# A change to a kernel

A Trainium2 kernel in Tile. Each change is traced through the code before it is run; then its result is given, and at the end why.

## The inputs

From the reference program:

~~~python
D_MODEL = 2048
BATCH = 1
SEQ = 1024
DEPTH = 1
ATT_HEADS = 16
ATT_KV_HEADS = 2
ATT_HEAD_DIM = 64
ATT_GROUP = ATT_HEADS // ATT_KV_HEADS
ATT_WIDTH = ATT_HEADS * ATT_HEAD_DIM
ATT_KV_WIDTH = ATT_KV_HEADS * ATT_HEAD_DIM
WINDOW = 128
BLOCK = 128
ROPE_THETA = 10000.0
GLA_HEADS = 4
GLA_WIDTH = D_MODEL // 2
GLA_KEY_WIDTH = GLA_WIDTH // 2
GLA_DK = GLA_KEY_WIDTH // GLA_HEADS
GLA_DV = GLA_WIDTH // GLA_HEADS
GLA_RANK = 16
GLA_NORMALIZER = 16.0
GLA_CHUNK = 16
MIX_WIDTH = ATT_WIDTH + GLA_WIDTH
SPLIT_SIZES = (ATT_WIDTH, ATT_KV_WIDTH, ATT_KV_WIDTH, ATT_WIDTH,
               GLA_KEY_WIDTH, GLA_KEY_WIDTH, GLA_WIDTH, GLA_WIDTH, GLA_RANK)
IN_WIDTH = sum(SPLIT_SIZES)
DN_ALPHA = (2.0 * DEPTH) ** 0.25
DN_BETA = (8.0 * DEPTH) ** -0.25
LN_EPS = 1e-5
RMS_EPS = 1e-5
kernel_name = "hymba_swa_sink_gla_deepnorm"
_first_inputs = setup_inputs
_narrow_inputs = setup_inputs
~~~

The reference program's inputs, by name, type and shape:

~~~text
x: float32 [1, 1024, 2048]
w_in: float32 [1, 2048, 5392]
w_gk_up: float32 [1, 16, 512]
b_gk: float32 [1, 512]
attn_sinks: float32 [1, 16]
gla_norm_w: float32 [1, 256]
w_out: float32 [1, 2048, 2048]
ln_g: float32 [1, 2048]
ln_b: float32 [1, 2048]
~~~

## The kernel

This version passes the check below. Parts that the changes do not touch are left out, as marked.

~~~python
import numpy as np
from contextlib import ExitStack
import concourse.bass as bass
from concourse import mybir
from concourse._compat import with_exitstack
F32 = mybir.dt.float32
F32R = mybir.dt.float32r
I32 = mybir.dt.int32
AF = mybir.ActivationFunctionType
ALU = mybir.AluOpType
AX = mybir.AxisListType
PSUM = bass.MemoryType.PSUM
DRAM = bass.MemoryType.DRAM
P = 128
S = 1024
D = 2048
T = 512
NB = 4
KT = 16
HA = 16
NH = 4
RANK = 16
ALPHA = 2.0 ** 0.25
NEG = -1e30
LN_EPS = 1e-5
RMS_EPS = 1e-5
E_QA, E_KA, E_VA, E_ZA, E_QG, E_KG, E_ZG = 0, 8, 9, 10, 18, 22, 26
C_ID, C_MQ, C_MK, C_MC, C_LV = 0, 128, 256, 384, 512
LEVELS = [0, 1, 2, 4, 8, 16]
C_DUP = C_LV + 32 * len(LEVELS)
C_N = C_DUP + 1
ORDER = [
    "K V q0 k0 v0 a0 z0 a1 z1 g0 h0 a2 z2 q1 k1 v1 a3 z3 g1 h1 a4 z4 q2 k2 v2 a5 z5 g2 h2 a6 z6 q3 k3 v3 a7 z7 g3 h3",
    "K V q0 k0 v0 a0 z0 a1 z1 g0 h0 a2 z2 q1 k1 v1 a3 z3 g1 h1 a4 z4 q2 k2 v2 a5 z5 g2 h2 a6 z6 q3 k3 v3 a7 z7 g3 h3",
]
def constants():
    c = np.zeros((P, C_N), np.float32)
    i = np.arange(P)
    c[:, C_ID:C_ID + P] = np.eye(P)
    c[:, C_MQ:C_MQ + P] = i[None, :] > i[:, None]
    c[:, C_MK:C_MK + P] = i[:, None] > i[None, :]
    c[:, C_MC:C_MC + P] = i[:, None] <= i[None, :]
    j, q = (i % 32)[:, None], np.arange(32)[None, :]
    for n, h in enumerate(LEVELS):
        if h == 0:
            m = j == q
        else:
            m = (j // (2 * h) == q // (2 * h)) & (j % (2 * h) < h) & (q % (2 * h) >= h)
        c[:, C_LV + 32 * n:C_LV + 32 * n + 32] = m
    c[:, C_DUP] = -1.0 * (i % 32 >= RANK)
    return c
def rope_tables():
    half = 32
    inv = np.float32(1.0) / (np.float32(10000.0) ** (np.arange(half, dtype=np.float32) * np.float32(2.0) / np.float32(64)))
    ang = np.arange(S, dtype=np.float32)[None, :] * inv.astype(np.float32)[:, None]
    cos, sin = np.cos(ang).astype(np.float32), np.sin(ang).astype(np.float32)
    return np.tile(cos, (4, 1)), np.concatenate([-sin, sin, -sin, sin], 0)
@with_exitstack
def build(ctx: ExitStack, tc, xT, xr, w_e, w_v, w_gk, w_up, b_gk, cos_d, sin_d, cst_d, sinks, wn_d, w_out, g_d, b_d, out):
    nc = tc.nc
    V, A, G, PE, SP = nc.vector, nc.scalar, nc.gpsimd, nc.tensor, nc.sync
    raw_p = ctx.enter_context(tc.tile_pool(name="raw", bufs=4))
    w_p = ctx.enter_context(tc.tile_pool(name="wsp", bufs=8))
    x_p = ctx.enter_context(tc.tile_pool(name="xsp", bufs=16))
    dr_p = ctx.enter_context(tc.tile_pool(name="ydram", bufs=1, space=DRAM))
    mm = ctx.enter_context(tc.tile_pool(name="mm", bufs=3, space=PSUM))
    side = ExitStack()
    cp = side.enter_context(tc.tile_pool(name="cp", bufs=1))
    ap = side.enter_context(tc.tile_pool(name="ap", bufs=1))
    so = side.enter_context(tc.tile_pool(name="so", bufs=1, space=PSUM))
    sd = side.enter_context(tc.tile_pool(name="sd", bufs=3, space=PSUM))
    x0 = ExitStack()
    x0_p = x0.enter_context(tc.tile_pool(name="x0", bufs=8))
    def load(src, pool=None, pieces=1, ahead=2000):
        r = (pool or raw_p).tile([P, 2, 512], F32, name="raw", tag="raw")
        v = src.rearrange("p (u c) -> p u c", u=2)
        with tc.high_priority(ahead):
            for i in range(pieces):
                u = slice(2 * i // pieces, 2 * (i + 1) // pieces)
                ins = SP.dma_start(r[:, u], v[:, u])
                if ahead == 0:
                    tc.keep_in_program_order(ins)
        return [r[:, 0], r[:, 1]]
    def split(src, pool, tag):
        hi = pool.tile([P, 512], F32R, name=tag + "h", tag=tag + "h")
        lo = pool.tile([P, 512], F32R, name=tag + "l", tag=tag + "l")
        with tc.high_priority():
            A.copy(hi, src)
            V.tensor_tensor(lo, src, hi.bitcast(F32), ALU.subtract)
        return hi, lo
    def load_split(src, pool, tag, ahead=2000):
        out = []
        for i in range(src.shape[-1] // 1024):
            out += [split(u, pool, tag) for u in load(src[:, 1024 * i:1024 * i + 1024], ahead=ahead)]
        return out
    cst = cp.tile([P, C_N], F32, name="cst")
    ident = cst[:, C_ID:C_ID + P]
    wuph = cp.tile([P, 512], F32R, name="wuph")
    wupl = cp.tile([P, 512], F32R, name="wupl")
    bgk = cp.tile([P, NH], F32, name="bgk")
    sink = cp.tile([P, HA], F32, name="sink")
    wn = cp.tile([P, 2], F32, name="wn")
    nsink = cp.tile([P, HA], F32, name="nsink")
    wnh = cp.tile([P, 2], F32, name="wnh")
    neg = cp.tile([P, P], F32, name="neg")
    one = cp.tile([P, 1], F32, name="one")
    mhalf = cp.tile([P, 2], F32, name="mhalf")
    def load_consts():
        wup = x0_p.tile([P, 512], F32, name="wup", bufs=1)
        for t, src in ((cst, cst_d), (wup, w_up), (bgk, b_gk), (sink, sinks), (wn, wn_d)):
            tc.keep_in_program_order(SP.dma_start(t, src))
        V.tensor_scalar(nsink, sink, -1.0, None, ALU.mult)
        V.tensor_scalar(wnh, wn, 0.5, None, ALU.mult)
        A.copy(wuph, wup)
        V.tensor_tensor(wupl, wup, wuph.bitcast(F32), ALU.subtract)
        G.memset(neg, NEG)
        G.memset(one, 1.0)
        G.memset(mhalf, -0.5)
    kh = [cp.tile([P, 640], F32R, name=f"kh{g}") for g in range(2)]
    kl = [cp.tile([P, 640], F32R, name=f"kl{g}") for g in range(2)]
    vt = cp.tile([P, 5, P], F32, name="vt")
    st = [cp.tile([P, 256], F32, name=f"state{h}") for h in range(NH)]
    acc_a = cp.tile([P, NB, 32], F32, name="acc_a")
    G.memset(acc_a, 0.0)
    ah = cp.tile([P, NB, P], F32R, name="ah")
    G.tensor_copy(ah, acc_a.rearrange('p c i -> p (c i)').unsqueeze(1).to_broadcast([P, NB, P]))
    al = cp.tile([P, NB, P], F32R, name="al")
    G.tensor_copy(al, acc_a.rearrange('p c i -> p (c i)').unsqueeze(1).to_broadcast([P, NB, P]))
    td = [dr_p.tile([P, 16, 4, 256], F32, name=f"td{f}") for f in range(2)]
    ys_d = dr_p.tile([P, 8 * T], F32, name="ysum")
    yd = [[dr_p.tile([P, 4 * T], F32, name=f"yd{H}_{q}") for q in range(4)] for H in range(2)]
    def main_f(ws, xs):
        accs = [mm.tile([P, T], F32, name="acc", tag="mm") for _ in ws]
        for k in range(KT):
            xh, xl = xs[k]
            c = slice((k % 4) * P, (k % 4) * P + P)
            for acc, w in zip(accs, ws):
                wh, wl = w[k // 4]
                PE.matmul(acc, wh[:, c], xh, start=(k == 0), stop=False)
                PE.matmul(acc, wh[:, c], xl, start=False, stop=False)
                PE.matmul(acc, wl[:, c], xh, start=False, stop=(k == KT - 1))
        return accs
    def main_v(w, xs):
        acc = [mm.tile([P, 2, 256], F32, name="accv", tag="mm") for _ in range(2)]
        for k in range(KT):
            wh, wl = w[k // 2]
            c = slice((k % 2) * 256, (k % 2) * 256 + 256)
            xh, xl = xs[k]
            for tb in range(NB):
                o = acc[tb // 2][:, tb % 2]
                t = slice(tb * P, tb * P + P)
                PE.matmul(o, xh[:, t], wh[:, c], start=(k == 0 and tb % 2 == 0), stop=False, skip_group_check=True)
                PE.matmul(o, xh[:, t], wl[:, c], start=False, stop=False, skip_group_check=True)
                PE.matmul(o, xl[:, t], wh[:, c], start=False, stop=(k == KT - 1), skip_group_check=True)
        return acc
    def silu2(acc, pool, tag, bufs):
        t = pool.tile([P, T], F32, name=tag, tag=tag, bufs=bufs)
        A.activation(t, acc, AF.Tanh, scale=0.5)
        V.scalar_tensor_tensor(t, t, 1.0, acc, ALU.add, ALU.mult)
        return t
    def rope(acc, tabs):
        cos, sin = tabs
        q = ap.tile([P, T], F32, name="rq", tag="rq")
        A.copy(q, acc)
        sw = ap.tile([P, T], F32, name="rs", tag="rs")
        for a in range(4):
            b = a ^ 1
            SP.dma_start(sw[32 * a:32 * a + 32], q[32 * b:32 * b + 32])
        V.tensor_tensor(q, q, cos, ALU.mult)
        G.tensor_tensor(sw, sw, sin, ALU.mult)
        V.tensor_tensor(q, q, sw, ALU.add)
        return q
    def keys(acc, tabs, H):
        r = rope(acc, tabs)
        for g in range(2):
            a, b = slice(64 * g, 64 * g + 64), slice(64 * (1 - g), 64 * (1 - g) + 64)
            if H:
                for t in (kh[g], kl[g]):
                    V.tensor_copy(t[:, 0:P], t[:, T:T + P].bitcast(F32))
            A.copy(kh[g][a, P:], r[a])
            A.copy(kh[g][b, P:], r[a])
            V.tensor_tensor(kl[g][a, P:], r[a], kh[g][a, P:].bitcast(F32), ALU.subtract)
            V.tensor_tensor(kl[g][b, P:], r[a], kh[g][a, P:].bitcast(F32), ALU.subtract)
    def values(acc, H):
        v = ap.tile([P, T], F32, name="va", tag="rq")
        A.copy(v, acc)
        if H:
            V.tensor_copy(vt[:, 0], vt[:, NB])
        pt = sd.tile([P, NB, P], F32, name="vtp", tag="sd")
        for n in range(NB):
            PE.transpose(pt[:, n], v[:, n * P:n * P + P], ident)
        A.copy(vt[:, 1:], pt)
    def attention(t, acc, tabs, H):
        g = t // 4
        r = rope(acc, tabs)
        qs = []
        for u in range(2):
            q = ap.tile([P, T], F32R, name=f"qs{u}", tag=f"qs{u}")
# ... lines 199 to 204 left out
        po = so.tile([P, T], F32, name="po", tag="po")
        pms = []
        for u in range(2):
            hd = 2 * t + u
            s = ap.tile([P, NB, P], F32, name="s", tag=f"s{u}")
            for pb in range(2):
                ps = sd.tile([P, 2, 256], F32, name="ps", tag="sd")
# ... lines 212 to 226 left out
            nm = ap.tile([P, NB], F32, name="nm", tag="nm", bufs=2)
            es = ap.tile([P, NB], F32, name="es", tag="es", bufs=2)
            sm = ap.tile([P, NB], F32, name="sm", tag="sm", bufs=2)
# ... lines 230 to 237 left out
            pt = sd.tile([P, NB, P], F32, name="pt", tag="sd")
            for n in range(NB):
                PE.transpose(pt[:, n], s[:, n], ident)
            pm = ap.tile([P, NB, 2, P], F32, name="pm", tag=f"pm{u}")
# ... lines 242 to 254 left out
    def store_y(y, H, f):
        SP.dma_start(yd[H][f // 4][:, (f % 4) * T:(f % 4 + 1) * T], y)
    def attention_out(t, po, acc, H):
        sz = silu2(acc, ap, "sza", 1)
        V.scalar_tensor_tensor(sz, po, 0.5, sz, ALU.mult, ALU.mult)
        store_y(sz, H, t)
    def low_rank(acc, wgk, k, r):
        u = k % 4
        PE.matmul(acc[32 * u:32 * u + 32], wgk[:, 32 * k:32 * k + 32], r, start=(k < 4), stop=(k >= 12), tile_position=(0, 32 * u), skip_group_check=True)
    def diag(t, h, nb):
        return bass.AP(t.tensor, t.offset, [list(t.ap[0]), [2 * h, nb], [T + h, 2], [1, h]])
    def planes(t, h, nb):
        return bass.AP(t.tensor, t.offset, [list(t.ap[0]), [2 * h, nb], [h, 2], [1, h]])
    def totals(t, h, nb):
        return bass.AP(t.tensor, t.offset + T + 2 * h - 1, [list(t.ap[0]), [2 * h, nb], [-h, 2], [0, h]])
    def decays(hd, lr):
        dd = gp.tile([P, 2, T], F32, name="dd", tag="dd")
        G.memset(dd[:, 0], 0.0)
        ps = sd.tile([P, T], F32, name="gk", tag="sd")
        PE.matmul(ps, wuph[:, hd * P:hd * P + P], lr, start=True, stop=False)
        PE.matmul(ps, wupl[:, hd * P:hd * P + P], lr, start=False, stop=True)
        e = gp.tile([P, T], F32, name="ge", tag="w", bufs=4)
        A.activation(e, ps, AF.Abs, bias=bgk[:, hd:hd + 1])
        A.activation(e, e, AF.Exp, scale=-1.0)
        A.activation(e, e, AF.Ln, bias=one)
        V.tensor_scalar(dd[:, 1], ps, bgk[:, hd:hd + 1], 0.0, ALU.add, ALU.min)
        G.tensor_tensor(dd[:, 1], dd[:, 1], e, ALU.subtract)
        return dd
    def level_operand(kq, dd, h):
        nb = T // (2 * h)
        w = gp.tile([P, T], F32, name="w", tag="w", bufs=4)
        A.activation(planes(w, h, nb), diag(dd, h, nb), AF.Exp, scale=1.0 / 16.0)
        V.tensor_tensor(planes(w, h, nb), diag(kq, h, nb), planes(w, h, nb), ALU.mult)
        V.tensor_tensor(diag(dd, h, nb), diag(dd, h, nb), totals(dd, h, nb), ALU.add)
        return w
    def level_products(kq, w, h):
        left, right = (kq[:, 0], kq[:, 1]) if h == 0 else (w, w)
        m = max(h, 32)
        ps = sd.tile([P, NB, m], F32, name="pa", tag="sd")
# ... lines 294 to 313 left out
    NEAR, FAR = [1, 2, 4, 8], [16, 32, 64]
    def gla_near(kq, ws):
        for h in [0] + NEAR:
            level_products(kq, ws.get(h), h)
    def gla_far(kq, dd, ws):
# ... lines 319 to 324 left out
        A.activation(dd, dd, AF.Exp, scale=1.0 / 16.0)
        V.tensor_tensor(kq, kq, dd, ALU.mult)
        qd = parts_of(kq[:, 1], "qd", [P, T], "w")
        pt = sd.tile([P, NB, P], F32, name="pk", tag="sd")
# ... lines 329 to 331 left out
    def parts_of(src, name, shape, tag=None):
        hi = gp.tile(shape, F32R, name=name + "h", tag=tag or name + "h", bufs=4 if tag else 1)
        lo = gp.tile(shape, F32R, name=name + "l", tag=tag or name + "l", bufs=4 if tag else 1)
        A.copy(hi, src)
        V.tensor_tensor(lo, src, hi.bitcast(F32), ALU.subtract)
        return hi, lo
    def product3(out, left, right, start, stop):
        (lh, ll), (rh, rl) = left, right
        return [PE.matmul(out, lh, rh, start=start, stop=False, skip_group_check=True),
                PE.matmul(out, lh, rl, start=False, stop=False, skip_group_check=True),
                PE.matmul(out, ll, rh, start=False, stop=stop, skip_group_check=True)]
    def gla_pairs(hd, v, dd, kd, qd, H):
        if H:
            sp = parts_of(st[hd], "sp", [P, 256])
        for pr in range(2):
            on = gp.tile([P, 2, 256], F32, name="on", tag="on", bufs=2)
            po = so.tile([P, 2, 256], F32, name="pg", tag="pg")
            ss = gp.tile([P, 2], F32, name="ss", tag="ss", bufs=2)
            for i in range(2):
                c = 2 * pr + i
                first, last = H == 0 and c == 0, H == 1 and c == NB - 1
                t = slice(c * P, c * P + P)
                vc = [x[:, c] for x in v]
                a = product3(po[:, i], (ah[:, c], al[:, c]), vc, i == 0, first)
                if i == 0:
                    head = a.pop(0)
                if not first:
                    a += product3(po[:, i], [x[:, t] for x in qd], sp, False, True)
                for x in a:
                    order(x, head)
                if not last:
                    pk = sd.tile([P, 256], F32, name="pkv", tag="sd")
                    product3(pk, [x[:, c] for x in kd], vc, True, True)
                    if first:
                        V.tensor_copy(st[hd], pk)
                    else:
                        V.scalar_tensor_tensor(st[hd], st[hd], dd[:, 1, c * P + P - 1:c * P + P], pk, ALU.mult, ALU.add)
                    if c < NB - 1:
                        sp = parts_of(st[hd], "sp", [P, 256])
                A.activation(on[:, i], po[:, i], AF.Square, accum_out=ss[:, i:i + 1])
            rs = rsqrt(gp, ss, 256.0, RMS_EPS, 2)
            for i in range(2):
                V.tensor_scalar(on[:, i], po[:, i], rs[:, i:i + 1], None, ALU.mult)
            yield pr, on
    def order(ins, head):
        with_dep = mybir.DependencyInfo(mybir.DependencyClass.NoSync, mybir.DependencyReason.DATA)
        tc.add_manual_dep(ins.ins, head.ins.name, with_dep, reason="after the bank's first")
        return ins
    def rsqrt(pool, ss, count, eps, n):
        v = pool.tile([P, n], F32, name="rv", tag="rv", bufs=2)
        r = pool.tile([P, n], F32, name="rr", tag="rr", bufs=2)
        q = pool.tile([P, n], F32, name="rt", tag="rt", bufs=2)
        V.tensor_scalar(v, ss, 1.0 / count, eps, ALU.mult, ALU.add)
        G.tensor_tensor(r, v, mh_of(n), ALU.pow)
        V.tensor_tensor(q, r, r, ALU.mult)
        V.tensor_tensor(q, q, v, ALU.mult)
        V.tensor_scalar(q, q, -0.5, 1.5, ALU.mult, ALU.add)
        V.tensor_tensor(r, r, q, ALU.mult)
        return r
    mh = [mhalf]
    def mh_of(n):
        return mh[0][:, :n]
    def gla_out(hd, gen, sz, H):
        for pr, on in gen:
            pt = sd.tile([P, 2, 2, P], F32, name="po", tag="sd")
            for u in range(2):
                for i in range(2):
                    PE.transpose(pt[:, u, i], on[:, i, u * P:u * P + P], ident)
            for u in range(2):
                c = slice(2 * pr * P, 2 * pr * P + 2 * P)
                z = sz[u][:, c].rearrange("p (i q) -> p i q", i=2)
                V.scalar_tensor_tensor(z, pt[:, u], wnh[:, u:u + 1], z, ALU.mult, ALU.mult)
        for u in range(2):
            store_y(sz[u], H, 8 + 2 * hd + u)
    class Job:
        def __init__(self, src, H, kind, evac=None, later=()):
            self.src, self.H, self.kind, self.evac, self.later = src, H, kind, evac, later
    jobs = []
    ctxs = [dict(), dict()]
    def e_job(H, e, evac=None, later=()):
        jobs.append(Job([w_e[e]], H, "f", evac, later))
    def half_jobs(H):
        c = ctxs[H]
        def qa(t):
            def evac(acc):
                c["acc", t] = acc
            def later():
                c["po", t] = attention(t, c.pop(("acc", t)), c["tabs"], H)
            e_job(H, E_QA + t, evac, (None, later))
        def za(t):
            e_job(H, E_ZA + t, lambda acc: attention_out(t, c.pop(("po", t)), acc, H))
        def q_job(hd):
            def evac(acc):
                c["kq", hd] = gp.tile([P, 2, T], F32, name="kq", tag="kq")
                A.mul(c["kq", hd][:, 1], acc, 128.0 ** -0.5)
            e_job(H, E_QG + hd, evac)
        def k_job(hd):
            def evac(acc):
                A.copy(c["kq", hd][:, 0], acc)
                c["dd", hd] = decays(hd, c["lr"])
                c["ws", hd] = {h: level_operand(c["kq", hd], c["dd", hd], h) for h in NEAR}
            e_job(H, E_KG + hd, evac)
        def v_job(hd):
            def evac(acc):
                v = c["v", hd] = [gp.tile([P, NB, 256], F32R, name=f"vg{i}", tag=f"vg{i}") for i in range(2)]
                for i in range(2):
                    o = slice(2 * i, 2 * i + 2)
                    A.copy(v[0][:, o], acc[i])
                    V.tensor_tensor(v[1][:, o], acc[i], v[0][:, o].bitcast(F32), ALU.subtract)
            def near():
                gla_near(c["kq", hd], c["ws", hd])
                c["ws", hd] = {h: level_operand(c["kq", hd], c["dd", hd], h) for h in FAR}
            def far():
                kd, qd = gla_far(c["kq", hd], c["dd", hd], c["ws", hd])
                c["pairs", hd] = gla_pairs(hd, c["v", hd], c["dd", hd], kd, qd, H)
            def pair():
                c.setdefault(("on", hd), []).append(next(c["pairs", hd]))
            jobs.append(Job([w_v[hd][:, :2048], w_v[hd][:, 2048:]], H, "v", evac, (near, far, pair, pair)))
        def zg(hd, u):
            def evac(acc):
                c["sz", hd, u] = silu2(acc, gp, f"szg{u}", 1)
            def later():
                gla_out(hd, c["on", hd], [c["sz", hd, 0], c["sz", hd, 1]], H)
            e_job(H, E_ZG + 2 * hd + u, evac, (None, later) if u else ())
        def ka():
            e_job(H, E_KA, lambda acc: keys(acc, c["tabs"], H))
        def va():
            e_job(H, E_VA, lambda acc: values(acc, H))
        make = {"K": ka, "V": va, "q": q_job, "k": k_job, "v": v_job, "g": lambda hd: zg(hd, 0), "h": lambda hd: zg(hd, 1), "a": qa, "z": za}
        for j in ORDER[H].split():
            make[j[0]](*map(int, j[1:]))
    def load_tabs(H):
        cos = ap.tile([P, T], F32, name="cos", tag="cos")
        sin = ap.tile([P, T], F32, name="sin", tag="sin")
        SP.dma_start(cos, cos_d[:, H * T:(H + 1) * T])
        SP.dma_start(sin, sin_d[:, H * T:(H + 1) * T])
        ctxs[H]["tabs"] = (cos, sin)
    def new_lr(H):
        ctxs[H]["x"] = []
        ctxs[H]["lracc"] = mm.tile([P, T], F32, name="lracc", tag="mm")
    def evac_lr(H):
        acc = ctxs[H].pop("lracc")
        lr = cp.tile([P, T], F32R, name="lr", tag="lr")
        A.copy(lr, acc)
        V.scalar_tensor_tensor(lr, lr.bitcast(F32), cst[:, C_DUP:C_DUP + 1], acc, ALU.mult, ALU.add)
        ctxs[H]["lr"] = lr
    half_jobs(0)
    n0 = len(jobs)
    half_jobs(1)
    n = len(jobs)
    paired = {0, n0 - 2, n0, n - 2}
    parts = {}
    def load_first(srcs):
        rs = [(p or raw_p).tile([P, 2, 512], F32, name="raw", tag="raw") for p in (x0_p, None, None)]
        for u in range(2):
            for r, src in zip(rs, srcs):
                tc.keep_in_program_order(SP.dma_start(r[:, u], src[:, 512 * u:512 * u + 512]))
        return [[r[:, 0], r[:, 1]] for r in rs]
    def begin(H, i):
        c = ctxs[H]
        new_lr(H)
        parts[i], parts[i + 1] = [], []
        xr = []
        if H:
            with tc.high_priority(2000):
                c["wgk"] = cp.tile([P, KT * 32], F32, name="wgk", tag="lr")
                SP.dma_start(c["wgk"], w_gk)
        for q in range(4):
            for j in range(2):
                src = xT[H, q][:, 1024 * j:1024 * j + 1024]
                if H:
                    xr += load(src)
                elif q or j:
                    xr += load(src, x0_p, 1, 0)
                if j == 0 and q % 2 == 0:
                    ws = [jobs[i + n].src[0][:, 512 * q:512 * q + 1024] for n in range(2)]
                    if H or q:
                        wr = [load(w, ahead=2000 * H) for w in ws]
                    else:
                        xr, *wr = load_first([src] + ws)
            for n in range(2):
                parts[i + n].append(split(wr[n][q % 2], w_p, "w"))
            for k in range(4 * q, 4 * q + 4):
                if H:
                    with tc.high_priority():
                        low_rank(c["lracc"], c["wgk"], k, xr[k])
                c["x"].append(split(xr[k], x_p, "x"))
            if H == 0 and q == 1:
                c["wgk"] = cp.tile([P, KT * 32], F32, name="wgk", tag="lr")
                tc.keep_in_program_order(SP.dma_start(c["wgk"], w_gk))
        if H == 0:
            parts[2] = load_split(jobs[2].src[0], w_p, "w", 0)
            load_consts()
        load_tabs(H)
        return xr
    def weight_sums(n):
        f, k, u = n // 16, n % 16 // 2, n % 2
        c = slice((k % 4) * 512 + u * 256, (k % 4) * 512 + u * 256 + 256)
        r = raw_p.tile([P, 4, 256], F32, name="raw", tag="raw")
        b11, b12, b21, b22 = r[:, 0], r[:, 1], r[:, 2], r[:, 3]
        for t, (eg, q) in ((b11, (f, 0)), (b12, (2 + f, 0)), (b21, (f, 2)), (b22, (2 + f, 2))):
            SP.dma_start(t, w_out[eg, q + k // 4][:, c])
        G.tensor_tensor(b11, b12, b11, ALU.subtract)
        G.tensor_tensor(b12, b22, b12, ALU.subtract)
        G.tensor_tensor(b22, b22, b11, ALU.subtract)
        G.tensor_tensor(b21, b21, b22, ALU.subtract)
        SP.dma_start(td[f][:, n % 16], r)
    def get(i):
        if i not in parts:
            parts[i] = [w for src in jobs[i].src for w in load_split(src, w_p, "w")]
        return parts.pop(i)
    pending = []
    def run_later():
        due = [f for n, f in pending if n == 0]
        pending[:] = [(n - 1, f) for n, f in pending if n > 0]
        for f in due:
            f()
    i = 0
    while i < n:
        H = jobs[i].H
        if i in (0, n0):
            xr0 = begin(H, i)
        group = [i, i + 1] if i in paired else [i]
        ws = [get(j) for j in group]
        if jobs[i].kind == "v":
            accs = [main_v(ws[0], ctxs[H]["x"])]
        else:
            accs = main_f(ws, ctxs[H]["x"])
        if i == 0:
            for k in range(KT):
                low_rank(ctxs[0]["lracc"], ctxs[0]["wgk"], k, xr0[k])
        if i in (0, n0):
            evac_lr(H)
        if i == 0:
            x0.close()
            gp = side.enter_context(tc.tile_pool(name="gp", bufs=1, reuse_waits="tile"))
        run_later()
        for j, acc in zip(group, accs):
            if jobs[j].evac:
                jobs[j].evac(acc)
            for at, f in enumerate(jobs[j].later):
                if f and at == 0:
                    f()
                elif f:
                    pending.append((at - 1, f))
        if i > 5 and i % 2 == 0 and i // 2 - 3 < 32:
            weight_sums(i // 2 - 3)
        i += len(group)
    while pending:
        run_later()
    side.close()
    op = ctx.enter_context(tc.tile_pool(name="op", bufs=5, space=PSUM, reuse_waits="tile"))
    lp = ctx.enter_context(tc.tile_pool(name="lp", bufs=1, reuse_waits="tile"))
    r_p = ctx.enter_context(tc.tile_pool(name="res", bufs=2, reuse_waits="tile"))
    pre = [lp.tile([P, D], F32, name=f"pre{tb}") for tb in range(2 * NB)]
    stats = [lp.tile([P, 4, 6], F32, name=f"stats{tb}") for tb in range(2 * NB)]
    gb = lp.tile([P, D], F32, name="gb")
    bb = lp.tile([P, D], F32, name="bb")
    eps = lp.tile([P, 1], F32, name="eps")
    G.memset(eps, LN_EPS)
    def y_raw(h, g, k, tag):
        r = x_p.tile([P, T], F32, name="yr", tag=tag)
        with tc.high_priority(2000):
            SP.dma_start(r, yd[h][2 * g + k // 4][:, (k % 4) * T:(k % 4 + 1) * T])
        return r
    def y_part(i, k):
        at = {1: "00", 2: "01", 3: "01", 4: "11", 5: "10", 6: "10", 7: "00"}[i]
        a = y_raw(int(at[0]), int(at[1]), k, "xh")
        kept = ys_d[:, k * T:k * T + T]
        if i == 3:
            b = x_p.tile([P, T], F32, name="yr", tag="xl")
            with tc.high_priority(2000):
                SP.dma_start(b, kept)
            G.tensor_tensor(a, a, b, ALU.subtract)
        more = {5: ((1, 1, 1),), 6: ((1, 1, 1), (0, 0, -1)), 7: ((1, 0, -1),)}
        for n, (h, g, sign) in enumerate(more.get(i, ())):
            b = y_raw(h, g, k, "xl" if n % 2 == 0 else "xh")
            G.tensor_tensor(a, a, b, ALU.add if sign > 0 else ALU.subtract)
        if i == 6:
            A.dma_start(kept, a)
        return split(a, x_p, "x")
    def w_part(i, fp, q, pool, tag):
        r = raw_p.tile([P, 2, 512], F32, name="raw", tag="raw")
        with tc.high_priority(2000):
            if i in (1, 2, 3):
                eg, w = {1: (fp, 0), 2: (fp, 2), 3: (2 + fp, 2)}[i]
                src = w_out[eg, w + q // 2][:, (q % 2) * 1024:(q % 2) * 1024 + 1024]
                SP.dma_start(r, src.rearrange("p (u c) -> p u c", u=2))
            else:
                j = {5: 0, 7: 1, 4: 2, 6: 3}[i]
                SP.dma_start(r.rearrange("p u (h c) -> p (u h) c", h=2), td[fp][:, 4 * q:4 * q + 4, j])
        return [split(r[:, u], pool, tag) for u in range(2)]
    def product(acc, y, w, t, k, first, last):
        (yh, yl), (wh, wl) = y, w
        c = slice(t * P, t * P + P)
        PE.matmul(acc, yh[:, c], wh, start=(first and k == 0), stop=False, skip_group_check=True)
        PE.matmul(acc, yh[:, c], wl, start=False, stop=False, skip_group_check=True)
        PE.matmul(acc, yl[:, c], wh, start=False, stop=(last and k == 7), skip_group_check=True)
    def norm(tb, tail):
        z, r0 = pre[tb], tb * P
        mv = lp.tile([P, 2], F32, name="mv", tag="mv", bufs=2)
        V.bn_aggr(mv, stats[tb])
        v = lp.tile([P, 1], F32, name="rv", tag="rv", bufs=2)
        q = lp.tile([P, 1], F32, name="rt", tag="rt", bufs=2)
        rs = lp.tile([P, 1], F32, name="rr", tag="rr", bufs=2)
# ... lines 637 to 651 left out
    late = []
    def stat(tb, eg):
        V.bn_stats(stats[tb][:, eg], pre[tb][:, eg * 512:eg * 512 + 512])
    def residual(tb):
        r = r_p.tile([P, 1024], F32, name="res", tag="res")
        SP.dma_start(r, xr[tb * P:tb * P + P, 1024:])
        V.scalar_tensor_tensor(pre[tb][:, 1024:], r, ALPHA, pre[tb][:, 1024:], ALU.mult, ALU.add)
    FIRST, LAST = (1, 5), (4, 3)
# ... lines 660 to 680 left out
    accs = {}
    count = 0
    def banks(n):
        nonlocal count
        out = []
        for _ in range(n):
            pool, tag = (mm, "mm") if count % 8 < 3 else (op, "op")
            out.append(pool.tile([P, 512], F32, name="acco", tag=tag))
            count += 1
        return out
    seq = (1, 6, 7, 4, 5, 3, 2)
    ys = {(seq[0], k): y_part(seq[0], k) for k in range(2)}
    for n, i in enumerate(seq[:-1]):
# ... lines 694 to 703 left out
        for fp in range(2):
            if i in FIRST:
                accs[fp] = banks(NB)
            for k in range(8):
                if k % 2 == 0:
                    ws = w_part(i, fp, k // 2, w_p, "w")
                    for k2 in (k, k + 1):
                        if fp == 1:
                            ys[seq[n + 1], k2] = y_part(seq[n + 1], k2)
                        elif (i, k2) not in ys:
                            ys[i, k2] = y_part(i, k2)
                for t in range(NB):
                    product(accs[fp][t], ys[i, k], ws[k % 2], t, k, i in FIRST, i in LAST)
                if i == 3 and fp == 0 and k % 2:
                    norm(NB + k // 2, False)
            for t in range(NB):
                collect(i, fp, t, accs[fp][t])
    ws = []
    for q in range(4):
        ws += list(zip(w_part(2, 0, q, w_p, "w"), w_part(2, 1, q, x_p, "x")))
    for f in late:
        f()
    for ts in ((0, 1), (2,), (3,)):
        acc = {(t, fp): a for t in ts for fp, a in zip(range(2), banks(2))}
        whole = len(ts) == 1
        if not whole:
            for k in range(8):
                for t, fp in acc:
                    product(acc[t, fp], ys[2, k], ws[k][fp], t, k, True, True)
        for t in ts:
            for fp in range(2):
                if whole:
                    for k in range(8):
                        product(acc[t, fp], ys[2, k], ws[k][fp], t, k, True, True)
                collect(2, fp, t, acc[t, fp])
            norm(t, t == NB - 1)
def layouts(x, w_in, w_gk_up, b_gk, attn_sinks, gla_norm_w, w_out, ln_g, ln_b):
    f = lambda a: np.ascontiguousarray(np.asarray(a, np.float32))
    x, w = np.asarray(x)[0], np.asarray(w_in)[0]
    a = {}
    a["xT"] = f(x.reshape(2, T, 4, 4, P).transpose(0, 2, 4, 3, 1).reshape(2, 4, P, 4 * T))
    a["xr"] = f(x)
    cols = np.concatenate([w[:, :3328], w[:, 4352:5376]], 1)
    a["w_e"] = f(cols.reshape(KT, P, 34, P).transpose(2, 1, 0, 3).reshape(34, P, KT * P))
    a["w_v"] = f(w[:, 3328:4352].reshape(KT, P, NH, 256).transpose(2, 1, 0, 3).reshape(NH, P, KT * 256))
    gk = np.zeros((P, KT, 32), np.float32)
    gk[:, :, :RANK] = gk[:, :, RANK:] = w[:, 5376:].reshape(KT, P, RANK).transpose(1, 0, 2)
    a["w_gk"] = f(gk.reshape(P, KT * 32))
    up = np.zeros((4, 32, 512), np.float32)
    up[:, :RANK] = up[:, RANK:] = np.asarray(w_gk_up)[0]
    a["w_up"] = f(up.reshape(P, 512))
    a["b_gk"] = f(np.asarray(b_gk)[0].reshape(NH, P).T)
    a["cos"], a["sin"] = (f(t) for t in rope_tables())
    a["cst"] = constants()
    a["sinks"] = f(np.broadcast_to(np.asarray(attn_sinks)[0], (P, HA)))
    a["wn"] = f(np.asarray(gla_norm_w)[0].reshape(2, P).T)
    a["w_out"] = f(np.asarray(w_out)[0].reshape(4, 4, P, 4, 512).transpose(3, 0, 2, 1, 4).reshape(4, 4, P, 2048))
    a["g"] = f(np.broadcast_to(np.asarray(ln_g)[0], (P, D)))
    a["b"] = f(np.broadcast_to(np.asarray(ln_b)[0], (P, D)))
    return a
def kernel(**inputs):
    import concourse.bacc as bacc
    import concourse.tile as tile
    from concourse.bass_utils import run_bass_kernel_spmd
    nc = bacc.Bacc("TRN2", target_bir_lowering=False, num_devices=1)
    arrays, args = {}, []
    for name, a in layouts(**inputs).items():
        arrays[f"in_{name}_dram"] = a
        args.append(nc.dram_tensor(f"in_{name}_dram", a.shape, mybir.dt.from_np(a.dtype), kind="ExternalInput").ap())
    out = nc.dram_tensor("out_0_dram", (S, D), F32, kind="ExternalOutput").ap()
    with tile.TileContext(nc, schedule_with_timeline_sim=True) as tc:
        build(tc, *args, out)
    r = run_bass_kernel_spmd(nc, [arrays], core_ids=[0])
    return np.asarray(r.results[0]["out_0_dram"]).reshape(1, S, D)
~~~

## The check

Each version is built for the chip and then run in the instruction-level simulator with its race detector on. The run must end, and the outputs must be finite and agree with the reference within bounds. A version can fail by a data race, a semaphore race, a deadlock, NaN or inf, wrong values, a read of memory that it has not written, or a refusal by the build. The simulator fills memory that was never written with NaN and refuses most reads of bytes that still belong to an earlier tile. Tile gives a tile its slot at its first write; tiles of one tag take their slots in the order in which the code first writes them, while other ready work may be reordered; a deadlock over slots is found when the kernel is built.

## Change 1, to the kernel above

~~~diff
--- before.py
+++ after.py
@@ -29,10 +29,7 @@
 LEVELS = [0, 1, 2, 4, 8, 16]
 C_DUP = C_LV + 32 * len(LEVELS)
 C_N = C_DUP + 1
-ORDER = [
-    "K V q0 k0 v0 a0 z0 a1 z1 g0 h0 a2 z2 q1 k1 v1 a3 z3 g1 h1 a4 z4 q2 k2 v2 a5 z5 g2 h2 a6 z6 q3 k3 v3 a7 z7 g3 h3",
-    "K V q0 k0 v0 a0 z0 a1 z1 g0 h0 a2 z2 q1 k1 v1 a3 z3 g1 h1 a4 z4 q2 k2 v2 a5 z5 g2 h2 a6 z6 q3 k3 v3 a7 z7 g3 h3",
-]
+ORDER = "K V q0 k0 a0 z0 a1 z1 g0 h0 a2 z2 q1 k1 a3 z3 g1 h1 a4 z4 q2 k2 a5 z5 g2 h2 a6 z6 q3 k3 a7 z7 g3 h3"
 def constants():
     c = np.zeros((P, C_N), np.float32)
     i = np.arange(P)
@@ -66,20 +63,10 @@
     mm = ctx.enter_context(tc.tile_pool(name="mm", bufs=3, space=PSUM))
     side = ExitStack()
     cp = side.enter_context(tc.tile_pool(name="cp", bufs=1))
-    ap = side.enter_context(tc.tile_pool(name="ap", bufs=1))
-    so = side.enter_context(tc.tile_pool(name="so", bufs=1, space=PSUM))
-    sd = side.enter_context(tc.tile_pool(name="sd", bufs=3, space=PSUM))
-    x0 = ExitStack()
-    x0_p = x0.enter_context(tc.tile_pool(name="x0", bufs=8))
-    def load(src, pool=None, pieces=1, ahead=2000):
-        r = (pool or raw_p).tile([P, 2, 512], F32, name="raw", tag="raw")
-        v = src.rearrange("p (u c) -> p u c", u=2)
-        with tc.high_priority(ahead):
-            for i in range(pieces):
-                u = slice(2 * i // pieces, 2 * (i + 1) // pieces)
-                ins = SP.dma_start(r[:, u], v[:, u])
-                if ahead == 0:
-                    tc.keep_in_program_order(ins)
+    def load(src):
+        r = raw_p.tile([P, 2, 512], F32, name="raw", tag="raw")
+        with tc.high_priority(2000):
+            SP.dma_start(r, src.rearrange("p (u c) -> p u c", u=2))
         return [r[:, 0], r[:, 1]]
     def split(src, pool, tag):
         hi = pool.tile([P, 512], F32R, name=tag + "h", tag=tag + "h")
@@ -88,10 +75,10 @@
             A.copy(hi, src)
             V.tensor_tensor(lo, src, hi.bitcast(F32), ALU.subtract)
         return hi, lo
-    def load_split(src, pool, tag, ahead=2000):
+    def load_split(src, pool, tag):
         out = []
         for i in range(src.shape[-1] // 1024):
-            out += [split(u, pool, tag) for u in load(src[:, 1024 * i:1024 * i + 1024], ahead=ahead)]
+            out += [split(u, pool, tag) for u in load(src[:, 1024 * i:1024 * i + 1024])]
         return out
     cst = cp.tile([P, C_N], F32, name="cst")
     ident = cst[:, C_ID:C_ID + P]
@@ -106,9 +93,9 @@
     one = cp.tile([P, 1], F32, name="one")
     mhalf = cp.tile([P, 2], F32, name="mhalf")
     def load_consts():
-        wup = x0_p.tile([P, 512], F32, name="wup", bufs=1)
+        wup = raw_p.tile([P, 2, 512], F32, name="raw", tag="raw")[:, 0]
         for t, src in ((cst, cst_d), (wup, w_up), (bgk, b_gk), (sink, sinks), (wn, wn_d)):
-            tc.keep_in_program_order(SP.dma_start(t, src))
+            SP.dma_start(t, src)
         V.tensor_scalar(nsink, sink, -1.0, None, ALU.mult)
         V.tensor_scalar(wnh, wn, 0.5, None, ALU.mult)
         A.copy(wuph, wup)
@@ -128,6 +115,7 @@
     G.tensor_copy(al, acc_a.rearrange('p c i -> p (c i)').unsqueeze(1).to_broadcast([P, NB, P]))
     td = [dr_p.tile([P, 16, 4, 256], F32, name=f"td{f}") for f in range(2)]
     ys_d = dr_p.tile([P, 8 * T], F32, name="ysum")
+    vd = [[dr_p.tile([P, NB, 512], F32, name=f"vd{H}_{F}") for F in range(2)] for H in range(2)]
     yd = [[dr_p.tile([P, 4 * T], F32, name=f"yd{H}_{q}") for q in range(4)] for H in range(2)]
     def main_f(ws, xs):
         accs = [mm.tile([P, T], F32, name="acc", tag="mm") for _ in ws]
@@ -140,19 +128,6 @@
                 PE.matmul(acc, wh[:, c], xl, start=False, stop=False)
                 PE.matmul(acc, wl[:, c], xh, start=False, stop=(k == KT - 1))
         return accs
-    def main_v(w, xs):
-        acc = [mm.tile([P, 2, 256], F32, name="accv", tag="mm") for _ in range(2)]
-        for k in range(KT):
-            wh, wl = w[k // 2]
-            c = slice((k % 2) * 256, (k % 2) * 256 + 256)
-            xh, xl = xs[k]
-            for tb in range(NB):
-                o = acc[tb // 2][:, tb % 2]
-                t = slice(tb * P, tb * P + P)
-                PE.matmul(o, xh[:, t], wh[:, c], start=(k == 0 and tb % 2 == 0), stop=False, skip_group_check=True)
-                PE.matmul(o, xh[:, t], wl[:, c], start=False, stop=False, skip_group_check=True)
-                PE.matmul(o, xl[:, t], wh[:, c], start=False, stop=(k == KT - 1), skip_group_check=True)
-        return acc
     def silu2(acc, pool, tag, bufs):
         t = pool.tile([P, T], F32, name=tag, tag=tag, bufs=bufs)
         A.activation(t, acc, AF.Tanh, scale=0.5)
@@ -430,14 +405,11 @@
                 A.copy(c["kq", hd][:, 0], acc)
                 c["dd", hd] = decays(hd, c["lr"])
                 c["ws", hd] = {h: level_operand(c["kq", hd], c["dd", hd], h) for h in NEAR}
-            e_job(H, E_KG + hd, evac)
-        def v_job(hd):
-            def evac(acc):
+                r = raw_p.tile([P, NB, 256], F32, name="raw", tag="raw")
+                SP.dma_start(r, vd[H][hd // 2][:, :, hd % 2 * 256:hd % 2 * 256 + 256])
                 v = c["v", hd] = [gp.tile([P, NB, 256], F32R, name=f"vg{i}", tag=f"vg{i}") for i in range(2)]
-                for i in range(2):
-                    o = slice(2 * i, 2 * i + 2)
-                    A.copy(v[0][:, o], acc[i])
-                    V.tensor_tensor(v[1][:, o], acc[i], v[0][:, o].bitcast(F32), ALU.subtract)
+                A.copy(v[0], r)
+                V.tensor_tensor(v[1], r, v[0].bitcast(F32), ALU.subtract)
             def near():
                 gla_near(c["kq", hd], c["ws", hd])
                 c["ws", hd] = {h: level_operand(c["kq", hd], c["dd", hd], h) for h in FAR}
@@ -446,7 +418,7 @@
                 c["pairs", hd] = gla_pairs(hd, c["v", hd], c["dd", hd], kd, qd, H)
             def pair():
                 c.setdefault(("on", hd), []).append(next(c["pairs", hd]))
-            jobs.append(Job([w_v[hd][:, :2048], w_v[hd][:, 2048:]], H, "v", evac, (near, far, pair, pair)))
+            e_job(H, E_KG + hd, evac, (None, near, far, pair, pair))
         def zg(hd, u):
             def evac(acc):
                 c["sz", hd, u] = silu2(acc, gp, f"szg{u}", 1)
@@ -457,8 +429,8 @@
             e_job(H, E_KA, lambda acc: keys(acc, c["tabs"], H))
         def va():
             e_job(H, E_VA, lambda acc: values(acc, H))
-        make = {"K": ka, "V": va, "q": q_job, "k": k_job, "v": v_job, "g": lambda hd: zg(hd, 0), "h": lambda hd: zg(hd, 1), "a": qa, "z": za}
-        for j in ORDER[H].split():
+        make = {"K": ka, "V": va, "q": q_job, "k": k_job, "g": lambda hd: zg(hd, 0), "h": lambda hd: zg(hd, 1), "a": qa, "z": za}
+        for j in ORDER.split():
             make[j[0]](*map(int, j[1:]))
     def load_tabs(H):
         cos = ap.tile([P, T], F32, name="cos", tag="cos")
@@ -481,49 +453,26 @@
     n = len(jobs)
     paired = {0, n0 - 2, n0, n - 2}
     parts = {}
-    def load_first(srcs):
-        rs = [(p or raw_p).tile([P, 2, 512], F32, name="raw", tag="raw") for p in (x0_p, None, None)]
-        for u in range(2):
-            for r, src in zip(rs, srcs):
-                tc.keep_in_program_order(SP.dma_start(r[:, u], src[:, 512 * u:512 * u + 512]))
-        return [[r[:, 0], r[:, 1]] for r in rs]
     def begin(H, i):
         c = ctxs[H]
         new_lr(H)
         parts[i], parts[i + 1] = [], []
         xr = []
-        if H:
-            with tc.high_priority(2000):
-                c["wgk"] = cp.tile([P, KT * 32], F32, name="wgk", tag="lr")
-                SP.dma_start(c["wgk"], w_gk)
+        with tc.high_priority(2000):
+            c["wgk"] = cp.tile([P, KT * 32], F32, name="wgk", tag="lr")
+            SP.dma_start(c["wgk"], w_gk)
         for q in range(4):
             for j in range(2):
-                src = xT[H, q][:, 1024 * j:1024 * j + 1024]
-                if H:
-                    xr += load(src)
-                elif q or j:
-                    xr += load(src, x0_p, 1, 0)
+                xr += load(xT[H, q][:, 1024 * j:1024 * j + 1024])
                 if j == 0 and q % 2 == 0:
-                    ws = [jobs[i + n].src[0][:, 512 * q:512 * q + 1024] for n in range(2)]
-                    if H or q:
-                        wr = [load(w, ahead=2000 * H) for w in ws]
-                    else:
-                        xr, *wr = load_first([src] + ws)
+                    wr = [load(jobs[i + n].src[0][:, 512 * q:512 * q + 1024]) for n in range(2)]
             for n in range(2):
                 parts[i + n].append(split(wr[n][q % 2], w_p, "w"))
             for k in range(4 * q, 4 * q + 4):
-                if H:
-                    with tc.high_priority():
-                        low_rank(c["lracc"], c["wgk"], k, xr[k])
+                with tc.high_priority():
+                    low_rank(c["lracc"], c["wgk"], k, xr[k])
                 c["x"].append(split(xr[k], x_p, "x"))
-            if H == 0 and q == 1:
-                c["wgk"] = cp.tile([P, KT * 32], F32, name="wgk", tag="lr")
-                tc.keep_in_program_order(SP.dma_start(c["wgk"], w_gk))
-        if H == 0:
-            parts[2] = load_split(jobs[2].src[0], w_p, "w", 0)
-            load_consts()
         load_tabs(H)
-        return xr
     def weight_sums(n):
         f, k, u = n // 16, n % 16 // 2, n % 2
         c = slice((k % 4) * 512 + u * 256, (k % 4) * 512 + u * 256 + 256)
@@ -540,6 +489,108 @@
         if i not in parts:
             parts[i] = [w for src in jobs[i].src for w in load_split(src, w_p, "w")]
         return parts.pop(i)
+    v_st = ExitStack()
+    vo = v_st.enter_context(tc.tile_pool(name="vo", bufs=5, space=PSUM))
+    vp = v_st.enter_context(tc.tile_pool(name="vp", bufs=1))
+    xsum = [vp.tile([P, T], F32, name=f"xsum{k}") for k in range(8)]
+    wsum = [vp.tile([P, 2, 512], F32, name=f"wsum{k}") for k in range(4)]
+    us = {(i, t): vp.tile([P, 512], F32, name=f"u{i}{t}") for i in (1, 5, 7) for t in range(NB)}
+    def fetch(t, src, pieces=1):
+        with tc.high_priority(2000):
+            for u in range(pieces):
+                o = t[:, u:u + 1] if pieces > 1 else t
+                SP.dma_start(o, src[:, 512 * u:512 * u + 512].unsqueeze(1) if pieces > 1 else src)
+        return t
+    def v_x(i, k):
+        def block(h, g):
+            return xT[h, 2 * g + k // 4][:, (k % 4) * T:(k % 4 + 1) * T]
+        def raw(h, g, tag):
+            return fetch(x_p.tile([P, T], F32, name="yr", tag=tag), block(h, g))
+        if i in (1, 2, 4):
+            a = raw(*{1: (0, 0), 2: (0, 1), 4: (1, 1)}[i], "xh")
+        elif i == 7:
+            a = raw(0, 0, "xh")
+            G.tensor_tensor(a, a, raw(1, 0, "xl"), ALU.subtract)
+        else:
+            a = xsum[k]
+            if i == 5:
+                fetch(a, block(1, 0))
+            b = raw(*{5: (1, 1), 6: (0, 0), 3: (0, 1)}[i], "xl")
+            G.tensor_tensor(a, a, b, ALU.add if i == 3 else ALU.subtract)
+        return split(a, x_p, "x")
+    def v_w(i, kp):
+        def block(g, F):
+            return w_v[F, 2 * g + kp // 2][:, (kp % 2) * 1024:(kp % 2) * 1024 + 1024]
+        def raw(g, F):
+            r = raw_p.tile([P, 2, 512], F32, name="raw", tag="raw")
+            if i == 1 and kp == 0:
+                return fetch(r, block(g, F), 2)
+            return fetch(r, block(g, F).rearrange("p (u c) -> p u c", u=2))
+        if i in (1, 2, 3):
+            r = raw(*{1: (0, 0), 2: (1, 0), 3: (1, 1)}[i])
+        elif i == 7:
+            r = raw(0, 1)
+            G.tensor_tensor(r, r, raw(1, 1), ALU.add)
+        else:
+            r = wsum[kp]
+            if i == 5:
+                fetch(r, block(0, 0).rearrange("p (u c) -> p u c", u=2))
+            G.tensor_tensor(r, r, raw(*{5: (0, 1), 6: (1, 1), 4: (1, 0)}[i]), ALU.add)
+        return [split(r[:, u], w_p, "w") for u in range(2)]
+    def v_collect(i, t, acc):
+        u1, u5, u7 = (us[j, t] for j in (1, 5, 7))
+        if i == 1:
+            A.copy(u1, acc)
+        elif i == 2:
+            o = us[5, t]
+            A.copy(o, acc)
+            SP.dma_start(vd[0][0][:, t], o)
+        elif i == 7:
+            A.copy(u7, acc)
+        elif i == 5:
+            A.copy(u5, acc)
+        elif i == 6:
+            V.tensor_tensor(u1, u1, acc, ALU.add)
+            V.tensor_tensor(u7, u7, u1, ALU.add)
+            o = raw_p.tile([P, 512], F32, name="raw", tag="raw")
+            V.tensor_tensor(o, u5, u7, ALU.subtract)
+            SP.dma_start(vd[1][1][:, t], o)
+            V.tensor_tensor(u5, u5, u1, ALU.subtract)
+        else:
+            o = u7 if i == 4 else u5
+            V.tensor_tensor(o, o, acc, ALU.add)
+            SP.dma_start(vd[1 if i == 4 else 0][0 if i == 4 else 1][:, t], o)
+    v_seq = (1, 2, 7, 5, 6, 4, 3)
+    v_xs, v_acc, v_n = {}, None, 0
+    for n, i in enumerate(v_seq):
+        if i != 2:
+            v_acc = []
+            for t in range(NB):
+                pool, tag = (mm, "mm") if v_n % 8 < 3 else (vo, "vo")
+                v_acc.append(pool.tile([P, 512], F32, name="accv", tag=tag))
+                v_n += 1
+        for k in range(8):
+            if (i, k) not in v_xs:
+                v_xs[i, k] = v_x(i, k)
+            if k % 2 == 0:
+                wv = v_w(i, k // 2)
+            if n + 1 < len(v_seq):
+                v_xs[v_seq[n + 1], k] = v_x(v_seq[n + 1], k)
+            (xh, xl), (wh, wl) = v_xs[i, k], wv[k % 2]
+            for t in range(NB):
+                c = slice(t * P, t * P + P)
+                PE.matmul(v_acc[t], xh[:, c], wh, start=(k == 0 and i != 2), stop=False, skip_group_check=True)
+                PE.matmul(v_acc[t], xh[:, c], wl, start=False, stop=False, skip_group_check=True)
+                PE.matmul(v_acc[t], xl[:, c], wh, start=False, stop=(k == 7 and i != 1), skip_group_check=True)
+        for t in range(NB):
+            v_collect(i, t, v_acc[t])
+        if i == 1:
+            load_consts()
+    v_st.close()
+    ap = side.enter_context(tc.tile_pool(name="ap", bufs=1, reuse_waits="tile"))
+    gp = side.enter_context(tc.tile_pool(name="gp", bufs=1, reuse_waits="tile"))
+    so = side.enter_context(tc.tile_pool(name="so", bufs=1, space=PSUM, reuse_waits="tile"))
+    sd = side.enter_context(tc.tile_pool(name="sd", bufs=3, space=PSUM, reuse_waits="tile"))
     pending = []
     def run_later():
         due = [f for n, f in pending if n == 0]
@@ -550,21 +601,12 @@
     while i < n:
         H = jobs[i].H
         if i in (0, n0):
-            xr0 = begin(H, i)
+            begin(H, i)
         group = [i, i + 1] if i in paired else [i]
         ws = [get(j) for j in group]
-        if jobs[i].kind == "v":
-            accs = [main_v(ws[0], ctxs[H]["x"])]
-        else:
-            accs = main_f(ws, ctxs[H]["x"])
-        if i == 0:
-            for k in range(KT):
-                low_rank(ctxs[0]["lracc"], ctxs[0]["wgk"], k, xr0[k])
+        accs = main_f(ws, ctxs[H]["x"])
         if i in (0, n0):
             evac_lr(H)
-        if i == 0:
-            x0.close()
-            gp = side.enter_context(tc.tile_pool(name="gp", bufs=1, reuse_waits="tile"))
         run_later()
         for j, acc in zip(group, accs):
             if jobs[j].evac:
@@ -574,8 +616,8 @@
                     f()
                 elif f:
                     pending.append((at - 1, f))
-        if i > 5 and i % 2 == 0 and i // 2 - 3 < 32:
-            weight_sums(i // 2 - 3)
+        if i > 3 and i % 2 == 0 and i // 2 - 2 < 32:
+            weight_sums(i // 2 - 2)
         i += len(group)
     while pending:
         run_later()
@@ -745,7 +787,7 @@
     a["xr"] = f(x)
     cols = np.concatenate([w[:, :3328], w[:, 4352:5376]], 1)
     a["w_e"] = f(cols.reshape(KT, P, 34, P).transpose(2, 1, 0, 3).reshape(34, P, KT * P))
-    a["w_v"] = f(w[:, 3328:4352].reshape(KT, P, NH, 256).transpose(2, 1, 0, 3).reshape(NH, P, KT * 256))
+    a["w_v"] = f(w[:, 3328:4352].reshape(4, 4, P, 2, 512).transpose(3, 0, 2, 1, 4).reshape(2, 4, P, 2048))
     gk = np.zeros((P, KT, 32), np.float32)
     gk[:, :, :RANK] = gk[:, :, RANK:] = w[:, 5376:].reshape(KT, P, RANK).transpose(1, 0, 2)
     a["w_gk"] = f(gk.reshape(P, KT * 32))
~~~

### Trace

1. The diff, in order.
 - `ORDER` becomes one string without `v` jobs: K, V, 4 q, 4 k, 8 a, 8 z, 4 g, 4 h, so 34 jobs a half.
 - `ap`, `so`, `sd` and `x0` are removed at the top. `load` loses its arguments.
 - `load_consts` takes `wup` from the `raw` tag.
 - `vd[H][F]` is added in DRAM, [128, 4, 512] each. `main_v` goes.
 - The `k` job now loads `vd` into a `raw` tile, fills `vg0`/`vg1`, and carries `(None, near, far, pair, pair)`.
 - `begin` is the same for both halves; `load_first` goes.
 - A new block adds pools `vo` (5 PSUM banks) and `vp`, with `fetch`, `v_x`, `v_w`, `v_collect` and a loop over `v_seq`. Afterwards `ap`, `gp`, `so`, `sd` open.
 - The main loop drops the `v` branch and shifts `weight_sums` by one.
 - The host layout of `w_v` becomes (2, 4, P, 2048).

2. Layout. `reshape(4, 4, P, 2, 512).transpose(3, 0, 2, 1, 4)` gives [F][q][p][k4][512]. `w_v[F, 2 * g + kp // 2][:, (kp % 2) * 1024:...]` covers K-tiles 2kp and 2kp+1 of half g. `wv[k % 2]` picks the right one. The x block `xT[h, 2 * g + k // 4]` matches. The indices agree.

3. Algebra: do the seven products give the four blocks? Write A_hg and B_gF, zero-based.
 - i=5: (A10−A11)(B00+B01). i=6: (A10−A11−A00)(B00+B01+B11). i=7: (A00−A10)(B01+B11).
 - i=4: A11(B00+B01+B11+B10). i=3: (A10−A11−A00+A01)B11. i=1, 2: A00·B00 and A01·B10.
 - This is Winograd's form with signs flipped: C00=p1+p2, C11=p5−(p1+p6+p7), C10=p1+p6+p7+p4, C01=p5−(p1+p6)+p3.
 - `v_collect` at i=6 makes u1=p1+p6, u7=p7+u1, stores u5−u7 to `vd[1][1]`, then sets u5=p5−u1. i=4 stores u7+p4 to `vd[1][0]`; i=3 stores u5+p3 to `vd[0][1]`; i=2 stores the continued bank to `vd[0][0]`. The signs are right.

4. PSUM. The tiles are numbered 0..23, taken only where `i != 2`: i=1 takes mm, mm, mm, vo; i=7 takes vo four times; i=5 takes mm, mm, mm, vo; i=6 takes vo four times; and so on. Three mm plus five vo banks make 8; later mm 3, so 2, sd 3 make 8. For i=2, `start=(k == 0 and i != 2)` is false, so it adds to the bits that i=1 set; the Trainium skill's PSUM page states that a matmul without the first flag adds where the bit is set. `A.copy(u1, acc)` reads between the two runs, tracked by Tile. Legal.

5. Slots. In the v loop at trip k, about 8−k current and k+1 next splits live in `xh` and in `xl`, 9 of 16, plus one or two raw ones. At i=7 two `raw` tiles are live of 4. Every tile's release hangs only on work written earlier. No cycle over slots appears.

6. SBUF during the v phase: raw 16384, wsp 32768, xsp 65536, vp 8·2048 + 4·4096 + 12·2048 = 57344, cp about 31200. The sum is about 203200 bytes, against about 208 KiB (212992). That leaves over 9 KB.

7. The k job's later list. With 34 jobs a half, k0's `near` runs at a0, `far` at z0 before attention 0, the pairs at a1 and z1, and h0's `gla_out` at a2. For k3 the second pair falls in the iteration after the paired g3/h3, ahead of `gla_out` in `pending`. Both `on` tiles then exist. The order holds.

8. The names shared by the new block and the loop around it. `half_jobs(1)` is followed by `n = len(jobs)`, so n = 68, and `paired = {0, 32, 34, 66}` is computed from it. The new block stands at the same indent, in the body of `build`, and says `for n, i in enumerate(v_seq):`. Is `n` a local of a nested function there? No: the nested functions `v_x`, `v_w`, `v_collect` end before `v_seq = (1, 2, 7, 5, 6, 4, 3)`. The loop therefore rebinds `build`'s own `n` to 0, 1, ..., 6, and leaves n = 6.

9. Is `n` restored before use? After the loop come `v_st.close()`, four pool openings, `pending = []`, `run_later` (its `n` belongs to its comprehensions), `i = 0`, then `while i < n:`. Nothing assigns n. `i` is reset, `n` is not. In `begin`, `for n in range(2)` is local to that function. So the main loop runs with n = 6.

10. Following that loop. i=0 does K and V of half 0; i=2 is q0; i=3 is k0; i=4 is a0, with `weight_sums(0)`; i=5 is z0; then i=6 and the loop ends. `while pending: run_later()` runs the two pairs. Written so far: `yd[0][0][:, 0:512]` by z0's `store_y`, and `td[0][:, 0]`. Half 1 never begins: no `yd[1][*]`, and `yd[0][1..3]` have no writer; `td[1]` has none.

11. The readers. The output phase begins with `ys = {(seq[0], k): y_part(seq[0], k) for k in range(2)}`. `y_part(1, 0)` reads `yd[0][0][:, 0:512]`, which is written. `y_part(1, 1)` reads `yd[0][0][:, 512:1024]`, which nothing wrote. At k=4 it reads `yd[0][1]`, a tile without any write. Product 6 reads `yd[1][0]`, and the weight parts for i=6 read `td[0]` and `td[1]` beyond row 0. All certain on every schedule.

12. In passing: `collect` and `norm` are partly left out; they come after product 1's reads of `yd` and cannot supply those missing writes. The builder's treatment of a read from a tile without a writer is not printed; whether it speaks at build or in the simulator, the subject is the same.

13. Weighing. The Winograd block, its banks and slots hold. The loop bound does not: `for n, i in enumerate(v_seq)` cuts 68 jobs to 6, and the output phase loads DRAM that was never written. The forecast is a read of unwritten memory; NaN showing up downstream is the next likeliest form, since the fill is NaN.

Verdict before the run: it reads memory that it has not written, or goes out of bounds (chance of passing: 3 in 100).

### Result

The version produced NaN or inf.

~~~text
NonfiniteError: yd0_0_105 has 65536 nan elements, 100%
~~~

## Trying a fix

Steps 8 to 11 found it: `for n, i in enumerate(v_seq):` leaves `n` at 6, so `while i < n:` stops early. The 65536 NaN elements are one 128 by 512 block of `yd0_0`, which fits `y_part(1, 1)`. The new loop needs its own counter name.

~~~diff
--- before.py
+++ after.py
@@ -563,5 +563,5 @@
     v_seq = (1, 2, 7, 5, 6, 4, 3)
     v_xs, v_acc, v_n = {}, None, 0
-    for n, i in enumerate(v_seq):
+    for vi, i in enumerate(v_seq):
         if i != 2:
             v_acc = []
@@ -575,6 +575,6 @@
             if k % 2 == 0:
                 wv = v_w(i, k // 2)
-            if n + 1 < len(v_seq):
-                v_xs[v_seq[n + 1], k] = v_x(v_seq[n + 1], k)
+            if vi + 1 < len(v_seq):
+                v_xs[v_seq[vi + 1], k] = v_x(v_seq[vi + 1], k)
             (xh, xl), (wh, wl) = v_xs[i, k], wv[k % 2]
             for t in range(NB):
~~~

With `vi` as counter, `n` stays 68, both halves run, and `weight_sums` runs at every even `i` from 4 to 66, giving 0 to 31. All `yd` and `td` blocks then have writers. The patch itself declares no new tile. The risk lies in the 62 jobs not built before: a slot cycle over `raw`, `w` or `vg0`, or a bound on the values. The order of their later calls holds, so a pass is likely. Chance of passing: 87 in 100.

The patched version passed the check.

The run confirms that the counter's name was the fault; the patched version was not run on a chip. The patch cures it: all 68 jobs run, with no order added and nothing of the change given up. The forecast's slot cycle and value error did not appear. Another place to mend is the bound, as `while i < len(jobs):`. The two hunks were tested only together.

## Why change 1 failed

The deciding rule comes from the code: a Python loop variable rebinds a name of the same function and keeps its last value. Before the change these lines were protected because no loop over `n` stood in `build`'s own body between `n = len(jobs)` and `while i < n:`; those in `begin` and `run_later` had scopes of their own.

A chip would be harmed: the program lacks 62 of 68 jobs whatever its memory holds. No chip run exists.

The trace in hindsight. Steps 8 to 11 decided the case and hold. The check reported the read as NaN; step 13 had forecast "a read of unwritten memory" and ranked NaN as "the next likeliest form". Step 12's doubt is settled in part: the build did not refuse the program, though it holds reads of tiles without a writer. The reported NaN is in `yd[0][0]`, which has one, so how the simulator treats a tile without a writer is not shown. The bytes of step 6, the banks of step 4 and the algebra of step 3 recount correctly. Steps 3 to 7 are supported by the patched version, which changes only the index name.

To carry over. When a change adds a loop to the body of a long builder function, check whether its index name is already a count or bound that a later loop in that function reads, and run that later loop's trips with the value left behind.
